# A change to a kernel

A Trainium2 kernel in raw Bass. Each change is traced through the code before it is run; then its result is given, and at the end why.

## The inputs

From the reference program:

~~~python
D_MODEL = 1024
BATCH = 1
SEQ = 256
DEPTH = 4
N_MIXERS = 3
N_RET_LAYERS = (DEPTH + 2) // 3
N_CONV_LAYERS = (DEPTH + 1) // 3
N_ATTN_LAYERS = DEPTH // 3
RET_QK_DIM = 256
RET_HEADS = D_MODEL // RET_QK_DIM
RET_V_DIM = 2 * RET_QK_DIM
RET_CHUNK = 128
RET_ROPE_BASE = 10000.0
RET_QK_WIDTH = RET_HEADS * RET_QK_DIM
RET_V_WIDTH = RET_HEADS * RET_V_DIM
RET_IN_WIDTH = 2 * RET_QK_WIDTH + 2 * RET_V_WIDTH
CONV_WIDTH = 31
CONV_PAD = (CONV_WIDTH - 1) // 2
ATTN_HEAD_DIM = 64
ATTN_HEADS = D_MODEL // ATTN_HEAD_DIM
DILATION_GROUPS = ((128, 1), (512, 4), (2048, 16))
N_ATTN_GROUPS = len(DILATION_GROUPS)
ATTN_IN_WIDTH = N_ATTN_GROUPS * 3 * ATTN_HEADS * ATTN_HEAD_DIM
ROPE_THETA = 500000.0
ROT_DIM = ATTN_HEAD_DIM // 4
FFN_HIDDEN = -(-8 * D_MODEL // (3 * 256)) * 256
RMS_EPS = 1e-6
LN_EPS = 1e-5
MASK_VALUE = -1e30
DEPTH_2 = 2
N_META = 16
EPS = 1e-6
A_HEADS = 4
A_WIDTH = D_MODEL
A_HEAD_DIM = A_WIDTH // A_HEADS
A_CHUNK = 64
B_WIDTH = D_MODEL
B_BLOCKS = 8
def setup_inputs(seed=0):
    out = dict(first_inputs(seed))
    for name, value in second_inputs(seed + 1).items():
        if name != "x":
            out[name + "_2"] = value
    return out
def setup_inputs(seed=0):
    import zlib
    import numpy as np
    out = dict(_drawn_inputs(seed))
    spreads = {}
    factors = {'mlstm_norm_2': 4.501,
     'lru_conv_b_2': 8.0,
     'lru_b_r_2': 200.0,
     'lru_b_i_2': 64.0,
     'c_lambda_2': 8.0,
     'c_subln_2': 20.739,
     'norm_mlp_2': 2.836,
     'lru_w_r_2': 3.277}
    for name, (base, spread) in spreads.items():
        noise = np.random.default_rng([zlib.crc32(name.encode()), seed]).standard_normal(out[name].shape)
        drawn = base * np.exp(spread * noise) if base else spread * noise
        out[name] = __import__('jax').numpy.asarray(drawn.astype(out[name].dtype))
    for name, factor in factors.items():
        out[name] = (out[name] * factor).astype(out[name].dtype)
    return out
~~~

## The kernel

This version passes the check below. Parts that the changes do not touch are left out, as marked.

~~~python
from contextlib import ExitStack
import math
import concourse.bass as bass
from concourse import mybir
import numpy as np
F32 = mybir.dt.float32
F32R = mybir.dt.float32r
ALU = mybir.AluOpType
ACT = mybir.ActivationFunctionType
AX = mybir.AxisListType.X
P = 128
D = 1024
DC = D // P
S1 = 256
META = 16
# ... lines 16 to 18 left out
RET_HEADS, RET_QK, RET_V = 4, 256, 512
# ... lines 20 to 37 left out
SLOTS = 4
SUB = 4
SUBS = 4
SLOT_TILES = 11
class Phase:
    def __init__(self, name, units, tiles=8, upo=1, pairs=False, body=0):
        self.name, self.units, self.tiles, self.upo, self.pairs = name, units, tiles, upo, pairs
        self.outs = units // upo
        self.body = body or max(SLOTS, 2 * upo)
        self.slots = next(n for n in (4, 3) if self.body % n == 0)
        self.sps = -(-tiles // SUB)
        self.subs = next(n for n in (4, 6) if self.body * self.sps % n == 0)
def plan():
    seq = []
    for layer in range(DEPTH):
# ... lines 53 to 64 left out
    loads, split = [0] * SLOTS, [0] * SLOTS
    for ph, after in zip(seq, seq[1:] + [None]):
        ph.out0, ph.pair0, ph.sub0, ph.after = out, pair, sub, after
        ph.chunkwise = ph.name.startswith("ffn_in")
        if after:
            after.before = ph
        ph.loads0, ph.split0 = list(loads), list(split)
# ... lines 72 to 82 left out
    first, second = {}, {}
# ... lines 84 to 87 left out
    half = 8
# ... lines 89 to 135 left out
        return np.ascontiguousarray(np.concatenate(list(parts.values()), 1), dtype=np.float32), where
# ... lines 137 to 150 left out
def build(nc, dram, out, const_at):
    at_a, at_b, at_c = const_at
    phases = plan()
    ph = {x.name: x for x in phases}
    with ExitStack() as ctx:
# ... lines 156 to 162 left out
        w_hi = [sbr(f"weights_hi{s}", [P, SUB, P]) for s in range(SUBS)]
        w_lo = [sbr(f"weights_lo{s}", [P, SUB, P]) for s in range(SUBS)]
# ... lines 165 to 178 left out
        rstd = sb("rstd", [P, S2])
# ... lines 180 to 187 left out
        PS = ctx.enter_context(nc.psum_tensor("acc", [P, 8, 512], F32))
# ... lines 189 to 193 left out
        proj1 = chunks(arena, 0, 48, S1)
        proj1_r = chunks(arena_r, 0, 48, S1)
# ... lines 196 to 203 left out
        part = chunks(arena, 24576, 2, S2)
# ... lines 205 to 214 left out
        ident, mean, ones, swap = const("ident"), const("mean"), const("ones"), const("swap")
# ... lines 216 to 224 left out
        split_ready = sem("split_ready")
        sub_multiplied = sem("sub_multiplied")
# ... lines 227 to 231 left out
        scaled = sem("post_scaled")
        out_evacuated = sem("out_evacuated")
# ... lines 234 to 237 left out
        squares_ready = sem("squares_ready")
        sum_ready = sem("sum_ready")
        rstd_ready = sem("rstd_ready")
# ... lines 241 to 249 left out
        FREE_BANKS, FREE_PAIRS, FREE_SUBS = 4, 2, 4
        def multiplied(phase, units):
            return units * phase.sps + (FREE_SUBS + phase.sub0)
        def evacuated(phase, n=None):
            return FREE_BANKS + phase.out0 + (phase.outs if n is None else n)
# ... lines 255 to 262 left out
        def spread(row, n):
            return row.unsqueeze(1).to_broadcast((row.shape[0], n, row.shape[1]))
# ... lines 265 to 267 left out
        ret_decay = region(arena, 64 * S1, RET_HEADS, 512)
        ret_p = region(arena, 72 * S1, 2, 512)
        ret_exp = region(arena, 72 * S1, 4, 512)
        ret_sq = region(arena, 76 * S1, 4, S1)
        ret_o = region(arena, 80 * S1, 4, S1)
        ret_hi = [proj1_r[:, 32 + n, :] for n in range(16)]
        ret_lo = [proj1_r[:, (2 * (n // 4) + n % 2) + (8 if n % 4 >= 2 else 0), :] for n in range(16)]
# ... lines 275 to 330 left out
        lam_s = chunks(arena, 64 * S2, 1, 2 * C_QK + 8)[:, 0, :]
        neg_lam = small[:, 30:31]
        subln = small[:, 31:32]
# ... lines 334 to 340 stand in the diff
        ab_sem = sems("ab_", "gate_sums log_in log_ready rows_ready floor_in floor_ready turned cols_ready v_turned "
                             "v_ready run_ready shifted w_ready scores_ready p_ready num_ready den_abs h_ready "
                             "squares_ready sum_ready rstd_ready mixed")
# ... lines 344 to 346 left out
        att_rounded, c_scaled, c_rounded = sem("att_rounded"), sem("c_output_scaled"), sem("c_output_rounded")
        c_sem = sems("c_", "lam_in lam_exp rotated roped v_staged v_turned v_ready scores_ready max_ready p_ready "
                           "pd_ready p_turned pt_ready o_ready squares_ready sum_ready rstd_ready mixed")
# ... lines 350 to 355 stand in the diff
        @block.sync
        def _(sp):
# ... lines 358 to 361 left out
            def load(phase, slot, unit):
                n = phase.tiles * P
                sp.dma_start(raw[slot][:, 0:phase.tiles, :].rearrange("p k f -> p (k f)"),
                             dram[phase.name][unit, :, 0:n]).then_inc(weights_loaded[slot], 16)
            for phase in phases:
                for s in range(phase.slots):
                    if phase.split0[s]:
                        sp.wait_ge(split_ready, phase.split0[s])
                    load(phase, s, s)
                with sp.Fori(1, phase.units // phase.slots) as i:
                    for s in range(phase.slots):
                        sp.wait_ge(split_ready, i * (phase.slots * phase.sps) + (phase.sub0 + (s - phase.slots + 1) * phase.sps))
# ... lines 374 to 397 left out
        def _(pe):
            def product(acc, hi, lo, src, first, last):
                src_hi, src_lo = src
                nc.tensor.matmul(acc, hi, src_hi, start=first, stop=False)
                nc.tensor.matmul(acc, hi, src_lo, start=False, stop=False)
                return nc.tensor.matmul(acc, lo, src_hi, start=False, stop=last)
            def multiply(phase, i, u, acc, src, ready=None):
                for k in range(phase.tiles):
                    kk = (u % phase.upo) * phase.tiles + k
                    sub = u * phase.sps + k // SUB
                    if k % SUB == 0:
                        pe.wait_ge(split_ready, i * (phase.body * phase.sps) + (phase.sub0 + sub + 1))
                    if ready:
                        pe.wait_ge(*ready(kk))
                    last = product(acc, w_hi[sub % phase.subs][:, k % SUB, :], w_lo[sub % phase.subs][:, k % SUB, :], src(kk),
# ... lines 413 to 422 stand in the diff
                            if u % 2 == 0:
                                pe.wait_ge(free, i * (body // 2) + (first_free + u // 2))
# ... lines 425 to 433 stand in the diff
                    pe.wait_ge(squares_ready, first + c + 1)
                    nc.tensor.matmul(PS[:, 4, 0:n], mean, sq[:, c % 4, 0:n], start=(c == 0), stop=(c == DC - 1))\
                        .then_inc(square_summed, 1)
            def post_sum(k, n, phase=None):
                chunks_added = DC if phase is None else DC - 1
# ... lines 439 to 443 left out
                last.then_inc(sum_ready, 1)
            def gated_pairs(phase, layer, src, ready):
                first = DC * (2 * layer + 1)
                for c in range(DC):
                    pe.wait_ge(split_ready, phase.sub0 + c + 1)
# ... lines 449 to 452 left out
                    last.then_inc(sub_multiplied, 1)
                def turn(i, again):
                    for u in range(phase.body):
# ... lines 456 to 460 left out
                        if not again and u == 0:
                            pe.wait_ge(square_summed, FREE_SQUARES + first + DC)
                            nc.tensor.matmul(PS[:, 3, 0:S1], mean, square_sum, start=True, stop=True).then_inc(mean_ready, 1)
# ... lines 464 to 502 stand in the diff
                    for u in range(phase.body):
                        g = u // 4
                        if u % 4 == 0:
                            pe.wait_ge(out_evacuated, i * (2 * groups) + (FREE_BANKS + phase.out0 + 2 * g - 2))
                        for s in range(phase.sps):
                            k = (u % 4) * phase.sps + s
                            sub = u * phase.sps + s
                            pe.wait_ge(split_ready, i * (phase.body * phase.sps) + (phase.sub0 + sub + 1))
# ... lines 511 to 513 left out
                            for t in range(2):
                                acc = PS[:, 2 * g + t, :]
# ... lines 516 to 519 left out
                            last.then_inc(sub_multiplied, 1)
            def conv(src, ready):
                C = conv_sem
# ... lines 523 to 553 left out
            def attention(src, ready):
# ... lines 555 to 570 left out
                def scores(i, it):
                    if it == 0:
                        pe.wait_ge(A["roped"], i * 3)
                    tile = slice(it * P, (it + 1) * P)
                    for g, (keys, at) in enumerate(((slice(0, S1), 0), (tile, S1), (tile, S1 + P))):
                        for e in range(2):
                            rows = slice(64 * e, 64 * e + 64)
                            last = nc.tensor.matmul(PS[:, 2 + 2 * it + e, at:at + keys.stop - keys.start],
                                                    att_q[rows, g, tile], att_k[rows, g, keys], start=True, stop=True)
                    last.then_inc(A["scores_ready"], 1)
# ... lines 581 to 774 left out
                                nc.tensor.matmul(PS[:, 5, 0:S2], mean, c_sq, start=True, stop=True).then_inc(A["sum_ready"], 1)
# ... lines 776 to 799 left out
            pe.sem_inc(sub_multiplied, FREE_SUBS)
# ... lines 801 to 804 left out
            def hidden(hi, lo, name):
                return (lambda k: (hi[:, k, :], lo[:, k, :])), (lambda k: (part_lo, hidden0[name] + k + 1))
            for layer in range(DEPTH):
                norm_sum(4 * layer, S1)
                src, ready = normed(2 * layer, S1)
                if layer % 3 == 0:
# ... lines 811 to 820 stand in the diff
                                  lambda k: (conv_sem["split"], k + 1))
                else:
                    attention(src, ready)
                    dense_outputs(ph["att_out"], lambda k: (att_hi[:, k, :], att_lo[:, k, :]), S1,
# ... lines 825 to 853 left out
        def _(act):
            chain = [0]
            def step(ins):
                chain[0] += 1
                ins.then_inc(act_chain, 1)
                act.wait_ge(act_chain, chain[0])
            def split_part(phase, i, u, j):
                slot = u % phase.slots
                n = min(SUB, phase.tiles - j * SUB)
                sub = u * phase.sps + j
                if j == 0:
                    act.wait_ge(weights_loaded[slot], i * (16 * phase.body // phase.slots)
                                + 16 * (phase.loads0[slot] + u // phase.slots + 1))
                act.wait_ge(sub_multiplied, i * (phase.body * phase.sps) + (phase.sub0 + sub + 1))
                nc.scalar.activation(w_hi[sub % phase.subs][:, 0:n, :], raw[slot][:, j * SUB:j * SUB + n, :], ACT.Copy)\
                    .then_inc(hi_ready, 1)
# ... lines 870 to 878 stand in the diff
                for u in range(phase.body):
                    if u + 1 < phase.body:
                        split(phase, turns - 1, u + 1)
                    elif phase.after:
# ... lines 883 to 886 left out
            def wait_unit(phase, i, u):
                act.wait_ge(sub_multiplied, i * (phase.body * phase.sps) + multiplied(phase, u + 1))
            def evacuate(phase, dst, n, func=ACT.Copy):
                def unit(i, u):
                    wait_unit(phase, i, u)
                    nc.scalar.activation(dst[:, i * phase.body + u, 0:n], PS[:, u % SLOTS, 0:n], func).then_inc(out_evacuated, 1)
                stream(phase, unit)
            def evacuate_values(j, phase):
                groups = phase.body // 4
                def unit(i, u):
                    g = u // 4
                    if j == 0 and u % 4 == 1:
                        act.wait_ge(ret_sem["exponent_ready"], 4)
                        nc.scalar.activation(ret_decay[:, i * groups + g, :], ret_exp[:, i * groups + g, :], ACT.Exp)\
                            .then_inc(ret_sem["decay_ready"], 1)
# ... lines 902 to 904 left out
                    act.wait_ge(ret_sem["roped"], 8 * j + 8)
                    for t in range(2):
# ... lines 907 to 927 stand in the diff
                    for u in range(phase.body):
                        if u + 1 < phase.body or not last:
                            split(phase, i, u + 1)
                        elif phase.after:
# ... lines 932 to 941 left out
            def square_h(k, phase, scaled_by=None, number=0):
                per = phase.body // phase.upo
                def unit(i, u):
                    if u % phase.upo < phase.upo - 1:
                        return
                    o = u // phase.upo
                    act.wait_ge(out_evacuated, i * per + evacuated(phase, o + 1))
                    act.wait_ge(y_added, i * per + (FREE_SQUARES - per + DC * post_index(k) + o + 1))
                    nc.scalar.activation(sq[:, o, :], h[:, i * per + o, :], ACT.Square).then_inc(y_squared, 1)
                    if scaled_by:
                        weight, col = scaled_by
                        nc.scalar.activation(xn_hi[S2][:, :, :][:, bass.ds(i * per + o, 1), :].rearrange("p c t -> p (c t)"),
                                             h[:, i * per + o, :], ACT.Copy,
                                             scale=param(weight, col, DC)[:, bass.ds(i * per + o, 1)]).then_inc(xh_ready, 1)
# ... lines 956 to 987 left out
            def gated_pairs(phase, layer):
# ... lines 989 to 991 left out
                def rounded(i, q, slot):
                    act.wait_ge(pair_done, i * 2 + (FREE_PAIRS + phase.pair0 + q + 1))
                    nc.scalar.activation(hid_hi[:, i * 2 + q, :], ffn_part[:, slot, :], ACT.Copy).then_inc(part_hi, 1)
# ... lines 995 to 1006 left out
                turns = phase.units // phase.body
# ... lines 1008 to 1024 left out
                turn(turns - 1, phase.after)
                rounded(turns - 1, 1, 1)
            def decay():
# ... lines 1028 to 1046 stand in the diff
                    q = u // 2
                    if u % 2 == 0:
                        wait_unit(phase, i, u)
                        nc.scalar.activation(silu[:, q, 0:S1], PS[:, u, 0:S1], ACT.Sigmoid,
                                             bias=param("conv_b_in", DC, DC)[:, bass.ds(i * 2 + q, 1)]).then_inc(gate_ready, 1)
# ... lines 1052 to 1058 left out
            def conv():
                C = conv_sem
                act.wait_ge(C["centered"], 1)
                nc.scalar.activation(conv_sq[:, :, :], conv_acc[:, :, :], ACT.Square).then_inc(C["squares_ready"], 1)
# ... lines 1063 to 1066 left out
                for c in range(DC):
                    nc.scalar.activation(conv_mix[:, c, :], conv_sq[:, c, :], ACT.Silu, bias=param("conv_ln_b", c),
                                         scale=param("conv_ln_g", c)).then_inc(C["mixed"], 1)
            def attention():
# ... lines 1071 to 1073 left out
                def exp(i, u):
                    act.wait_ge(A["max_ready"], i * 4 + (u - 3))
                    nc.scalar.activation(att_p[:, u % 2, :], att_s[:, u % 2, :], ACT.Exp, bias=att_max[:, u % 2, 1:2],
                                         scale=0.125, accum_out=att_den[:, u % 2:u % 2 + 1]).then_inc(A["p_ready"], 1)
                def scale_o(i, u):
# ... lines 1079 to 1081 left out
                    nc.scalar.activation(att_o[:, it, e * 64:(e + 1) * 64], PS[:, 7, S1 + u * 64:S1 + (u + 1) * 64], ACT.Copy,
                                         scale=att_rden[:, u % 2:u % 2 + 1]).then_inc(A["o_scaled"], 1)
# ... lines 1084 to 1187 left out
                def unit(i, u):
                    wait_unit(phase, i, u)
                    act.wait_ge(part_ready, i * phase.body + (hidden0[phase.name] - DEPTH * FFN + u + 1))
                    nc.scalar.activation(silu[:, u % 2, :], PS[:, u % SLOTS, 0:S2], ACT.Relu).then_inc(out_evacuated, 1)
# ... lines 1192 to 1254 left out
            for layer in range(DEPTH):
                if layer == 0:
                    step(nc.scalar.activation(lg, param("decay", 0, 16), ACT.Exp))
                    nc.scalar.activation(lg, lg, ACT.Ln, bias=one, scale=-1.0).then_inc(ret_sem["lg_ready"], 1)
# ... lines 1259 to 1262 left out
                if layer % 3 == 0:
                    j = layer // 3
                    evacuate(ph[f"ret_qk{layer}"], proj1, S1)
                    evacuate_values(j, ph[f"ret_v{layer}"])
# ... lines 1267 to 1274 stand in the diff
                    exp_tables()
                    conv()
                    exp_tables()
                    evacuate_y(4 * layer + 1, ph["conv_out"], bias="conv_b_out")
# ... lines 1279 to 1313 left out
        def _(dve):
            chain = [0]
            def step(ins):
                chain[0] += 1
                ins.then_inc(dve_chain, 1)
                dve.wait_ge(dve_chain, chain[0])
            stt = nc.vector.scalar_tensor_tensor
            def split_part(phase, i, u, j):
                slot = u % phase.slots
                n = min(SUB, phase.tiles - j * SUB)
                sub = u * phase.sps + j
                dve.wait_ge(hi_ready, i * (phase.body * phase.sps) + (phase.sub0 + sub + 1))
                nc.vector.tensor_tensor(w_lo[sub % phase.subs][:, 0:n, :], raw[slot][:, j * SUB:j * SUB + n, :],
                                        w_hi[sub % phase.subs][:, 0:n, :].bitcast(F32), ALU.subtract).then_inc(split_ready, 1)
# ... lines 1328 to 1336 stand in the diff
                            unit(i, u)
                for u in range(phase.body):
                    if u + 1 < phase.body:
                        split(phase, turns - 1, u + 1)
# ... lines 1341 to 1346 left out
            def wait_unit(phase, i, u):
                dve.wait_ge(sub_multiplied, i * (phase.body * phase.sps) + multiplied(phase, u + 1))
            def pre_norm(k, number, src, n, weight, col, residues=False):
                dve.wait_ge(rstd_ready, k + 1)
                def rest(c):
                    dve.wait_ge(xh_ready, DC * number + c + 1)
                    nc.vector.tensor_tensor(xn_lo[n][:, c, :], xt[:, c % 4, 0:n], xn_hi[n][:, c, :].bitcast(F32), ALU.subtract)\
                        .then_inc(x_split, 1)
                for c in range(DC):
                    if c >= 4:
                        dve.wait_ge(x_split, DC * number + c - 3)
                    out, value, scale = xt[:, c % 4, 0:n], src[:, c, 0:n], rstd[:, 0:n]
                    if residues:
                        out, value, scale = in_residues(out), by_residue(value), by_residue(scale)
# ... lines 1361 to 1365 left out
            def stream_late(phase, unit):
                turns = phase.units // phase.body
                def turn(i, first, last=False):
                    for u in range(phase.body):
# ... lines 1370 to 1375 left out
                        elif not first:
                            unit(i - 1, phase.body - 1)
                turn(0, True)
                with dve.Fori(1, turns - 1) as i:
# ... lines 1380 to 1386 stand in the diff
                if k >= 16 or k % 4 == 1:
                    step(nc.vector.memset(ssum[:, 0:n], 0.0))
                def output(i, u):
                    if u % phase.upo < phase.upo - 1:
# ... lines 1391 to 1394 left out
                    if unit:
                        unit(i, u)
                    dve.wait_ge(y_squared, i * per + (DC * post_index(k) + o + 1))
                    dve.wait_ge(y_added, i * per + (FREE_SQUARES + DC * post_index(k) + o))
# ... lines 1399 to 1405 stand in the diff
                def scale(c):
                    stt(y[:, c, 0:S1], y[:, c, 0:S1], param("norm_w", col + c), rstd[:, 0:S1], ALU.mult, ALU.mult).then_inc(scaled, 1)
                def rest(c):
                    dve.wait_ge(xh_ready, DC * number + c + 1)
                    stt(xn_lo[S1][:, c, :], x[:, c, :], param("norm_w", col + DC + c), xn_hi[S1][:, c, :].bitcast(F32),
                        ALU.mult, ALU.subtract).then_inc(x_split, 1)
                def add(c):
                    dve.wait_ge(scaled, posts + c + 1)
                    nc.vector.tensor_tensor(x[:, c, :], x[:, c, :], y[:, c, 0:S1], ALU.add).then_inc(x_ready, 1)
                split_part(phase, 0, 1, 1)
                dve.wait_ge(rstd_ready, k + 1)
# ... lines 1417 to 1438 left out
            def add_to_h(k, phase, scaled_by=None, number=0, factor=False):
                banks = SLOTS if phase.upo == 1 else 2
                per = phase.body // phase.upo
                def unit(i, u):
# ... lines 1443 to 1454 left out
                def rest(i, u):
                    o = u // phase.upo
                    m = i * per + o
                    weight, col = scaled_by
                    dve.wait_ge(xh_ready, i * per + (DC * number + o + 1))
                    stt(xn_lo[S2][:, bass.ds(m, 1), :].rearrange("p c t -> p (c t)"), h[:, m, :],
                        param(weight, col, DC)[:, bass.ds(m, 1)],
                        xn_hi[S2][:, bass.ds(m, 1), :].rearrange("p c t -> p (c t)").bitcast(F32), ALU.mult, ALU.subtract)\
                        .then_inc(x_split, 1)
# ... lines 1464 to 1468 left out
            def gated_pairs(phase, layer):
# ... lines 1470 to 1474 left out
                def rest(i, q, slot):
                    m = i * 2 + q
                    dve.wait_ge(part_hi, i * 2 + (FFN * layer + q + 1))
                    nc.vector.tensor_tensor(hid_lo[:, m, :], ffn_part[:, slot, :], hid_hi[:, m, :].bitcast(F32), ALU.subtract)\
                        .then_inc(part_lo, 1)
# ... lines 1480 to 1526 left out
            def square_relu(phase):
                first = hidden0[phase.name]
                def unit(i, u):
                    dve.wait_ge(out_evacuated, i * phase.body + evacuated(phase, u + 1))
                    nc.vector.tensor_tensor(part[:, u % 2, :], silu[:, u % 2, :], silu[:, u % 2, :], ALU.mult).then_inc(part_ready, 1)
                    dve.wait_ge(part_ready, i * phase.body + (first - DEPTH * FFN + u + 3))
                    m = i * phase.body + u
                    split_hidden(mlp_hi[:, m, :], mlp_lo[:, m, :], part[:, u % 2, :], i * phase.body, u, first)
                stream(phase, unit)
            def exponents(j):
                after, before = const("after"), const("before")
# ... lines 1538 to 1546 left out
            def rotate(j, phase):
                R = ret_sem
# ... lines 1549 to 1553 left out
                def begin(m, parity):
# ... lines 1555 to 1559 left out
                def end(m, parity):
                    x1, x2, t = parts(m, parity)
                    nc.vector.tensor_tensor(t[:, 2, :], x2, cos, ALU.mult).then_inc(R["half_rotated"], 1)
                    dve.wait_ge(R["half_rotated"], m * 2 + (16 * j + 2))
                    nc.vector.tensor_tensor(x1, t[:, 0, :], t[:, 1, :], ALU.subtract)
                    nc.vector.tensor_tensor(x2, t[:, 2, :], t[:, 3, :], ALU.add).then_inc(R["roped"], 1)
# ... lines 1566 to 1574 left out
                turns = phase.units // phase.body
                turn(0, True)
                with dve.Fori(1, turns - 1) as i:
                    turn(i, False)
# ... lines 1579 to 1612 stand in the diff
                mine = range(PE_TAPS, CONV_TAPS)
                half = len(mine) // 2
                def product(i, q):
                    u = 2 * q + 1
                    wait_unit(phase, i, u)
                    dve.wait_ge(gate_ready, i * 2 + (phase.pair0 + q + 1))
                    stt(conv_u[:, i * 2 + q, CONV_PAD:CONV_PAD + S1], PS[:, u, 0:S1],
                        param("conv_b_in", 0, DC)[:, bass.ds(i * 2 + q, 1)], silu[:, q, 0:S1], ALU.add, ALU.mult).then_inc(pair_done, 1)
                def taps(m, parity, numbers):
                    dve.wait_ge(pair_done, m + (FREE_PAIRS + phase.pair0 + 1))
                    for n in numbers:
                        w = param("conv_w_dw", 0, DC * CONV_TAPS)[:, bass.ds(m * CONV_TAPS + mine[n], 1)]
                        u = conv_u[:, m, mine[n]:mine[n] + S1]
                        acc = conv_odd[:, parity, :] if n % 2 else conv_acc[:, m, :]
# ... lines 1627 to 1654 left out
                turns = phase.units // phase.body
# ... lines 1656 to 1670 left out
                nc.vector.tensor_tensor(conv_sq, conv_acc, spread(rstd[:, 0:S1], DC), ALU.mult).then_inc(C["scaled"], 1)
# ... lines 1672 to 1794 left out
                def gated(hd):
                    for c in range(2):
                        last = nc.vector.tensor_tensor(ab_hh[:, c, :], ab_den[:, 1, :], PS[:, 3 + c, 0:S2], ALU.mult)
                    step(last)
                    nc.vector.tensor_tensor(ab_hh, ab_hh, proj2[:, 24 + 2 * hd:26 + 2 * hd, :], ALU.mult).then_inc(A["h_ready"], 1)
# ... lines 1800 to 1930 left out
                    nc.vector.tensor_tensor(c_k, c_k, c_t[:, 1, :], ALU.add).then_inc(A["roped"], 1)
# ... lines 1932 to 1999 left out
            def final_norm():
                dve.wait_ge(rstd_ready, 21)
                for c in range(DC):
                    stt(y[:, c, :], h[:, c, :], param("norm_final", c), rstd[:, :], ALU.mult, ALU.mult).then_inc(final_ready, 1)
# ... lines 2004 to 2009 left out
            stt(lam_t[:, 0, :], lam, -1.0, lam, ALU.mult, ALU.min).then_inc(lru_sem["lam_ready"], 1)
            for layer in range(DEPTH):
                j = layer // 3
                if layer == 0:
                    exponents(0)
                    split(phases[0], 0, 0)
                pre_norm(4 * layer, 2 * layer, x, S1, "norm_w", (4 * layer) * DC, layer % 3 == 2)
# ... lines 2017 to 2025 stand in the diff
                else:
                    attention()
                    sum_squares(4 * layer + 1, ph["att_out"], S1)
# ... lines 2029 to 2047 left out
def kernel(**inputs):
# ... lines 2049 to 2053 left out
    def units(w, halves=1):
        k, m = w.shape
        t = k // P // halves
        return np.ascontiguousarray(w.reshape(halves, t, P, m // P, P).transpose(3, 0, 2, 1, 4).reshape(m // P * halves, P, t * P))
    def interleaved(w):
# ... lines 2059 to 2064 stand in the diff
    (const_a, at_a), (const_b, at_b), (const_c, at_c) = constants()
    arrays = {"const_a": const_a, "const_b": const_b, "const_c": const_c}
    arrays["x"] = np.ascontiguousarray(a["x"][0].T.reshape(DC, P, S1).transpose(1, 0, 2))
    arrays["meta"] = np.ascontiguousarray(a["meta_tokens_2"].T.reshape(DC, P, META).transpose(1, 0, 2))
    for layer in range(DEPTH):
        j = layer // 3
        if layer % 3 == 0:
            u = units(a["ret_w_in"][j])
            arrays[f"ret_qk{layer}"] = np.ascontiguousarray(u[:16])
# ... lines 2074 to 2080 stand in the diff
            arrays["conv_out"] = units(a["conv_w_out"][0])
        else:
            u = units(a["attn_w_in"][0]).reshape(3, 3, DC, P, D)
# ... lines 2084 to 2099 left out
    for layer in range(2):
# ... lines 2101 to 2128 left out
~~~

## The check

Each version is built for the chip and then run in the instruction-level simulator with its race detector on. The run must end, and the outputs must be finite and agree with the reference within bounds. A version can fail by a data race, a semaphore race, a deadlock, NaN or inf, wrong values, a read of memory that it has not written, or a refusal by the build. The simulator fills memory that was never written with NaN and refuses most reads of bytes that still belong to an earlier tile. The race detector takes semaphore waits and drains, with what follows from them, as order. Queue order serves between TensorE's matmuls and transposes, except in the row-tile case below; on another engine it does not order a compute instruction's write after an earlier compute instruction's read, whatever the distance. It also counts as data races, when nothing orders them, two engines on one PSUM bank and 32-partition quadrant, reads included; two matmuls from different row tiles of one tiling mode into one bank and quadrant; and two Pool instructions in which different Q7 cores both read or both write the same 16 partitions, the cores being counted from each operand's start partition. A wait on an engine's compute instruction covers its earlier compute instructions. Most reads of SBUF or PSUM bytes last written under another tensor's name are refused, padding included.

## Change 1, to the kernel above

~~~diff
--- before.py
+++ after.py
@@ -334,7 +334,7 @@
         def sems(prefix, names):
             return {n: sem(prefix + n) for n in names.split()}
         ret_sem = sems("ret_", "lg_ready exponent_ready decay_ready half_rotated roped scores_ready p_ready "
-                               "o_ready squares_ready sum_ready rstd_ready gated split")
+                               "o_ready squares_ready squares_added sum_ready rstd_ready gated scaled rounded split")
         conv_sem = sems("conv_", "diag_ready taps_summed tapped folded acc_ready mean_ready centered squares_ready var_ready rstd_ready scaled mixed split")
         att_sem = sems("att_", "rotated roped v_staged v_turned v_ready scores_ready max_ready p_ready den_ready "
                                "p_turned pt_ready o_ready o_scaled o_turned mixed")
@@ -350,6 +350,8 @@
         FREE_SQUARES = 4
         hidden0 = {f"ffn_in{n}": FFN * n for n in range(DEPTH)}
         hidden0.update({f"mlp_in{n}": DEPTH * FFN + MLP * n for n in range(2)})
+        def ret_split(j, k):
+            return 7 * j + (k // 4 + 1 if k < 12 else k - 8)
         def post_index(k):
             return k // 2 if k < 16 else k - 9
         block = ctx.enter_context(nc.Block())
@@ -413,10 +415,10 @@
                                    kk == 0, kk == phase.upo * phase.tiles - 1)
                     if k % SUB == SUB - 1 or k == phase.tiles - 1:
                         last.then_inc(sub_multiplied, 1)
-            def dense(phase, src, n, free, first_free, ready):
+            def dense(phase, src, n, free, first_free, ready, begin=0):
                 body = phase.body
                 banks = SLOTS if phase.upo == 1 else 2
-                with pe.Fori(0, phase.units // body) as i:
+                with pe.Fori(begin, phase.units // body) as i:
                     for u in range(body):
                         o = u // phase.upo
                         if phase.pairs:
@@ -425,9 +427,9 @@
                         elif u % phase.upo == 0:
                             pe.wait_ge(free, i * (body // phase.upo) + (first_free + o))
                         multiply(phase, i, u, PS[:, o % banks, 0:n], src, ready if u < phase.upo else None)
-            def dense_outputs(phase, src, n, ready):
+            def dense_outputs(phase, src, n, ready, begin=0):
                 banks = SLOTS if phase.upo == 1 else 2
-                dense(phase, src, n, out_evacuated, FREE_BANKS + phase.out0 - banks + 1, ready)
+                dense(phase, src, n, out_evacuated, FREE_BANKS + phase.out0 - banks + 1, ready, begin)
             def norm_sum(k, n):
                 first = DC * (k // 2)
                 for c in range(DC):
@@ -464,39 +466,61 @@
                 turn(1, False)
                 with pe.Fori(2, phase.units // phase.body) as i:
                     turn(i, True)
+            def ret_scores(j, hd):
+                pe.wait_ge(ret_sem["roped"], 8 * j + 8)
+                acc = PS[:, 4 + hd % 2, :]
+                for kt in range(2):
+                    for c in range(2):
+                        last = nc.tensor.matmul(acc[:, kt * S1:(kt + 1) * S1],
+                                                proj1[:, 8 + 2 * hd + c, kt * P:(kt + 1) * P], proj1[:, 2 * hd + c, :],
+                                                start=(c == 0), stop=(c == 1))
+                last.then_inc(ret_sem["scores_ready"], 1)
             def retention(j, layer):
-                g_end = evacuated(ph[f"ret_g{layer}"])
                 R = ret_sem
-                pe.wait_ge(R["roped"], 8 * j + 8)
-                pe.wait_ge(out_evacuated, g_end)
-                def scores(hd):
-                    acc = PS[:, 4 + hd % 2, :]
-                    for kt in range(2):
-                        for c in range(2):
-                            last = nc.tensor.matmul(acc[:, kt * S1:(kt + 1) * S1],
-                                                    proj1[:, 8 + 2 * hd + c, kt * P:(kt + 1) * P], proj1[:, 2 * hd + c, :],
-                                                    start=(c == 0), stop=(c == 1))
-                    last.then_inc(R["scores_ready"], 1)
-                scores(0)
-                for hd in range(RET_HEADS):
-                    n = 4 * j + hd
-                    pe.wait_ge(R["p_ready"], n + 1)
-                    if hd >= 2:
-                        pe.wait_ge(R["gated"], n - 1)
+                phase = ph[f"ret_out{layer}"]
+                pe.wait_ge(out_evacuated, evacuated(phase, 0))
+                def weigh(hd, half):
                     first = 6 if hd % 2 == 0 else 2
-                    for e in range(4):
+                    for e in range(2 * half, 2 * half + 2):
                         acc = PS[:, first + e // 2, (e % 2) * S1:(e % 2 + 1) * S1]
                         for kt in range(2):
                             last = nc.tensor.matmul(acc, ret_v[:, kt, hd * RET_V + e * P:hd * RET_V + (e + 1) * P],
                                                     ret_p[:, hd % 2, kt * S1:(kt + 1) * S1], start=(kt == 0), stop=(kt == 1))
-                    last.then_inc(R["o_ready"], 1)
-                    if hd + 1 < RET_HEADS:
-                        scores(hd + 1)
-                    pe.wait_ge(R["squares_ready"], n + 1)
-                    for e in range(4):
-                        last = nc.tensor.matmul(PS[:, hd % 2, 0:S1], mean, ret_sq[:, e, :], start=(e == 0), stop=(e == 3))
+                    if half:
+                        last.then_inc(R["o_ready"], 1)
+                def mean_square(hd):
+                    pe.wait_ge(R["squares_added"], 4 * j + hd + 1)
+                    for e in range(2):
+                        last = nc.tensor.matmul(PS[:, hd % 2, 0:S1], mean, ret_sq[:, e, :], start=(e == 0), stop=(e == 1))
                     last.then_inc(R["sum_ready"], 1)
-                pe.wait_ge(R["gated"], 4 * j + 3)
+                def part_output(sub, o, quarter):
+                    pe.wait_ge(split_ready, phase.sub0 + sub + 1)
+                    for k in range(SUB):
+                        pe.wait_ge(R["split"], ret_split(j, SUB * quarter + k))
+                        last = product(PS[:, 4 + o, 0:S1], w_hi[sub % phase.subs][:, k, :], w_lo[sub % phase.subs][:, k, :],
+                                       (ret_hi[SUB * quarter + k], ret_lo[SUB * quarter + k]),
+                                       quarter == k == 0, quarter == SUB - 1 and k == SUB - 1)
+                    last.then_inc(sub_multiplied, 1)
+                for hd in range(RET_HEADS):
+                    pe.wait_ge(R["p_ready"], 4 * j + hd + 1)
+                    if hd >= 2:
+                        pe.wait_ge(R["gated"], 4 * j + hd - 1)
+                        pe.wait_ge(R["squares_ready"], 4 * j + hd - 1)
+                    weigh(hd, 0)
+                    if hd:
+                        mean_square(hd - 1)
+                    weigh(hd, 1)
+                    if hd + 2 < RET_HEADS:
+                        ret_scores(j, hd + 2)
+                part_output(0, 0, 0)
+                part_output(1, 0, 1)
+                mean_square(RET_HEADS - 1)
+                part_output(2, 1, 0)
+                part_output(3, 1, 1)
+                part_output(4, 0, 2)
+                part_output(5, 1, 2)
+                part_output(6, 0, 3)
+                part_output(7, 1, 3)
             def ret_values(phase, src):
                 groups = phase.body // 4
                 with pe.Fori(0, phase.units // phase.body) as i:
@@ -811,10 +835,12 @@
                     j = layer // 3
                     dense_outputs(ph[f"ret_qk{layer}"], src, S1, ready)
                     ret_values(ph[f"ret_v{layer}"], src)
+                    ret_scores(j, 0)
+                    ret_scores(j, 1)
                     dense_outputs(ph[f"ret_g{layer}"], src, S1, ready)
                     retention(j, layer)
                     dense_outputs(ph[f"ret_out{layer}"], lambda k: (ret_hi[k], ret_lo[k]), S1,
-                                  lambda k: (ret_sem["split"], 4 * j + k // 4 + 1))
+                                  lambda k: (ret_sem["split"], ret_split(j, k)), 1)
                 elif layer % 3 == 1:
                     conv(src, ready)
                     dense_outputs(ph["conv_out"], lambda k: (conv_hi[:, k, :], conv_lo[:, k, :]), S1,
@@ -870,9 +896,9 @@
             def split(phase, i, u):
                 for j in range(phase.sps):
                     split_part(phase, i, u, j)
-            def stream(phase, unit):
+            def stream(phase, unit, begin=0):
                 turns = phase.units // phase.body
-                with act.Fori(0, turns - 1) as i:
+                with act.Fori(begin, turns - 1) as i:
                     for u in range(phase.body):
                         split(phase, i, u + 1)
                         unit(i, u)
@@ -907,21 +933,28 @@
                         nc.scalar.activation(ret_v_heads[:, t, i * groups + g, :], PS[:, 2 * g + t, :], ACT.Copy)\
                             .then_inc(out_evacuated, 1)
                 stream(phase, unit)
-            def evacuate_y(k, phase, bias=None):
+            def evacuate_y(k, phase, bias=None, ahead=False):
                 banks = SLOTS if phase.upo == 1 else 2
                 per = phase.body // phase.upo
-                def unit(i, u):
+                def unit(i, u, first_bank=0):
                     if u % phase.upo < phase.upo - 1:
                         return
                     o = u // phase.upo
-                    acc = PS[:, o % banks, 0:S1]
+                    acc = PS[:, first_bank + o % banks, 0:S1]
                     extra = {} if bias is None else {"bias": param(bias, 0, DC)[:, bass.ds(i * per + o, 1)]}
-                    wait_unit(phase, i, u)
+                    if first_bank:
+                        act.wait_ge(sub_multiplied, multiplied(phase, phase.body) + o - 1)
+                    else:
+                        wait_unit(phase, i, u)
                     act.wait_ge(y_added, i * per + (FREE_SQUARES - per + DC * post_index(k) + o + 1))
                     nc.scalar.activation(sq[:, o, 0:S1], acc, ACT.Square, **extra).then_inc(y_squared, 1)
                     nc.scalar.activation(y[:, i * per + o, 0:S1], acc, ACT.Copy if bias is None else ACT.Identity, **extra)\
                         .then_inc(out_evacuated, 1)
-                stream(phase, unit)
+                if ahead:
+                    split(phase, 1, 0)
+                    unit(0, 1, 4)
+                    unit(0, 3, 4)
+                stream(phase, unit, 1 if ahead else 0)
             def stream_late(phase, unit):
                 turns = phase.units // phase.body
                 def turn(i, first, last=False):
@@ -1028,19 +1061,35 @@
                 for hd in range(RET_HEADS):
                     act.wait_ge(ret_sem["exponent_ready"], 4 + hd + 1)
                     nc.scalar.activation(ret_decay[:, hd, :], ret_exp[:, hd, :], ACT.Exp).then_inc(ret_sem["decay_ready"], 1)
-            def retention(j):
+            def retention(j, phase):
                 R = ret_sem
+                def rounded(hd, e=None):
+                    before = 7 * j + hd
+                    act.wait_ge(R["scaled"], before + (e or 0) + 1)
+                    part = slice(0, 4) if e is None else slice(e, e + 1)
+                    nc.scalar.activation(proj1_r[:, 32 + 4 * hd:36 + 4 * hd, :][:, part, :], ret_o[:, part, :], ACT.Copy)\
+                        .then_inc(R["rounded"], 1)
                 for hd in range(RET_HEADS):
                     n = 4 * j + hd
                     first = 6 if hd % 2 == 0 else 2
                     act.wait_ge(R["o_ready"], n + 1)
                     nc.scalar.activation(ret_sq[:, :, :], PS[:, first:first + 2, :].rearrange("p b (e t) -> p (b e) t", t=S1),
                                          ACT.Square).then_inc(R["squares_ready"], 1)
+                    if hd:
+                        rounded(hd - 1)
+                    if hd == 3:
+                        split_part(phase, 0, 2, 0)
                     act.wait_ge(R["sum_ready"], n + 1)
                     step(nc.scalar.activation(lnv[:, 0:S1], PS[:, hd % 2, 0:S1], ACT.Ln, bias=rms_eps, scale=float(D) / RET_V))
-                    if hd >= 1:
-                        act.wait_ge(R["gated"], n)
                     nc.scalar.activation(rstd[:, 0:S1], lnv[:, 0:S1], ACT.Exp, scale=-0.5).then_inc(R["rstd_ready"], 1)
+                    if hd == 1:
+                        split(phase, 0, 1)
+                rounded(3, 0)
+                rounded(3, 1)
+                split_part(phase, 0, 2, 1)
+                rounded(3, 2)
+                rounded(3, 3)
+                split(phase, 0, 3)
             def conv_in(phase):
                 C = conv_sem
                 def unit(i, u):
@@ -1267,8 +1316,8 @@
                     nc.scalar.preload_act_table(ACT.Silu)
                     evacuate(ph[f"ret_g{layer}"], proj1[:, 32:48, :], S1, ACT.Silu)
                     exp_tables()
-                    retention(j)
-                    evacuate_y(4 * layer + 1, ph[f"ret_out{layer}"])
+                    retention(j, ph[f"ret_out{layer}"])
+                    evacuate_y(4 * layer + 1, ph[f"ret_out{layer}"], ahead=True)
                 elif layer % 3 == 1:
                     nc.scalar.preload_act_table(ACT.Sigmoid)
                     conv_in(ph["conv_in"])
@@ -1328,9 +1377,9 @@
             def split(phase, i, u):
                 for j in range(phase.sps):
                     split_part(phase, i, u, j)
-            def stream(phase, unit=None):
+            def stream(phase, unit=None, begin=0):
                 turns = phase.units // phase.body
-                with dve.Fori(0, turns - 1) as i:
+                with dve.Fori(begin, turns - 1) as i:
                     for u in range(phase.body):
                         split(phase, i, u + 1)
                         if unit:
@@ -1380,7 +1429,7 @@
                     turn(i, False)
                 turn(turns - 1, False, True)
                 unit(turns - 1, phase.body - 1)
-            def sum_squares(k, phase, n, unit=None, rest=None, late=False):
+            def sum_squares(k, phase, n, unit=None, rest=None, late=False, ahead=False):
                 per = phase.body // phase.upo
                 if post_index(k):
                     dve.wait_ge(sum_ready, post_index(k))
@@ -1399,7 +1448,15 @@
                     nc.vector.tensor_tensor(ssum[:, 0:n], ssum[:, 0:n], sq[:, o, 0:n], ALU.add).then_inc(y_added, 1)
                     if rest:
                         rest(i, u)
-                (stream_late if late and phase.upo > 1 else stream)(phase, output)
+                if ahead:
+                    split(phase, 1, 0)
+                    output(0, 1)
+                    output(0, 3)
+                    stream(phase, output, 1)
+                elif late and phase.upo > 1:
+                    stream_late(phase, output)
+                else:
+                    stream(phase, output)
             def split_residual(layer, phase):
                 k, number = 4 * layer + 1, 2 * layer + 1
                 posts, col = DC * (2 * layer), (4 * layer + 1) * DC
@@ -1579,34 +1636,67 @@
                 turn(turns - 1, False, phase.after)
                 end(2 * RET_HEADS - 1, 1)
                 dve.wait_ge(R["roped"], 8 * j + 8)
+            def decayed(j, hd):
+                dve.wait_ge(ret_sem["decay_ready"], 4 * j + 4)
+                dve.wait_ge(ret_sem["scores_ready"], 4 * j + hd + 1)
+                stt(ret_p[:, hd % 2, :], PS[:, 4 + hd % 2, :], RET_QK ** -0.5, ret_decay[:, hd, :], ALU.mult, ALU.mult)\
+                    .then_inc(ret_sem["p_ready"], 1)
             def retention(j, layer):
                 R = ret_sem
-                dve.wait_ge(R["decay_ready"], 4 * j + 4)
-                def decayed(hd):
-                    dve.wait_ge(R["scores_ready"], 4 * j + hd + 1)
-                    if hd >= 2:
-                        dve.wait_ge(R["o_ready"], 4 * j + hd - 1)
-                    stt(ret_p[:, hd % 2, :], PS[:, 4 + hd % 2, :], RET_QK ** -0.5, ret_decay[:, hd, :], ALU.mult, ALU.mult)\
-                        .then_inc(R["p_ready"], 1)
-                dve.wait_ge(out_evacuated, evacuated(ph[f"ret_g{layer}"]))
-                decayed(0)
-                for hd in range(RET_HEADS):
-                    if hd + 1 < RET_HEADS:
-                        decayed(hd + 1)
+                phase = ph[f"ret_out{layer}"]
+                first_split = 7 * j
+                def gated(hd):
                     first = 6 if hd % 2 == 0 else 2
+                    dve.wait_ge(R["o_ready"], 4 * j + hd + 1)
+                    g = proj1[:, 32 + 4 * hd:36 + 4 * hd, :]
+                    nc.vector.tensor_tensor(g, g, PS[:, first:first + 2, :].rearrange("p b (e t) -> p (b e) t", t=S1), ALU.mult)\
+                        .then_inc(R["gated"], 1)
+                def added(hd):
+                    dve.wait_ge(R["squares_ready"], 4 * j + hd + 1)
+                    nc.vector.tensor_tensor(ret_sq[:, 0:2, :], ret_sq[:, 0:2, :], ret_sq[:, 2:4, :], ALU.add)\
+                        .then_inc(R["squares_added"], 1)
+                def scale(hd, e=None):
+                    part = slice(0, 4) if e is None else slice(e, e + 1)
+                    dve.wait_ge(R["gated"], 4 * j + hd + 1)
                     dve.wait_ge(R["rstd_ready"], 4 * j + hd + 1)
-                    g = proj1[:, 32 + 4 * hd:36 + 4 * hd, :]
-                    step(nc.vector.tensor_tensor(g, g, spread(rstd[:, 0:S1], 4), ALU.mult))
-                    nc.vector.tensor_tensor(ret_o, g, PS[:, first:first + 2, :].rearrange("p b (e t) -> p (b e) t", t=S1), ALU.mult)\
-                        .then_inc(R["gated"], 1)
-                    dve.wait_ge(R["gated"], 4 * j + hd + 1)
-                    hi = proj1_r[:, 32 + 4 * hd:36 + 4 * hd, :]
-                    step(nc.vector.tensor_copy(hi, ret_o))
+                    nc.vector.tensor_tensor(ret_o[:, part, :], proj1[:, 32 + 4 * hd:36 + 4 * hd, :][:, part, :],
+                                            spread(rstd[:, 0:S1], part.stop - part.start), ALU.mult).then_inc(R["scaled"], 1)
+                def rest(hd, e):
+                    lo = proj1_r[:, 8 * (e // 2) + 2 * hd + e % 2, :]
+                    return nc.vector.tensor_tensor(lo, ret_o[:, e, :], proj1[:, 32 + 4 * hd + e, :], ALU.subtract)
+                def rest_of_head(hd):
+                    dve.wait_ge(R["rounded"], first_split + hd + 1)
                     for n in range(2):
                         last = nc.vector.tensor_tensor(proj1_r[:, 8 * n + 2 * hd:8 * n + 2 * hd + 2, :], ret_o[:, 2 * n:2 * n + 2, :],
-                                                       hi[:, 2 * n:2 * n + 2, :].bitcast(F32), ALU.subtract)
+                                                       proj1[:, 32 + 4 * hd + 2 * n:34 + 4 * hd + 2 * n, :], ALU.subtract)
                     last.then_inc(R["split"], 1)
-                    dve.wait_ge(R["split"], 4 * j + hd + 1)
+                    dve.wait_ge(R["split"], first_split + hd + 1)
+                def rest_of_chunk(e):
+                    dve.wait_ge(R["rounded"], first_split + 3 + e + 1)
+                    rest(3, e).then_inc(R["split"], 1)
+                dve.wait_ge(out_evacuated, evacuated(phase, 0))
+                for hd in range(RET_HEADS):
+                    gated(hd)
+                    added(hd)
+                    if hd + 2 < RET_HEADS:
+                        decayed(j, hd + 2)
+                    if hd:
+                        rest_of_head(hd - 1)
+                    if hd < 3:
+                        scale(hd)
+                    if hd == 1:
+                        split(phase, 0, 1)
+                split_part(phase, 0, 2, 0)
+                scale(3, 0)
+                scale(3, 1)
+                rest_of_chunk(0)
+                split_part(phase, 0, 2, 1)
+                scale(3, 2)
+                rest_of_chunk(1)
+                scale(3, 3)
+                rest_of_chunk(2)
+                rest_of_chunk(3)
+                split(phase, 0, 3)
             def conv():
                 C = conv_sem
                 phase = ph["conv_in"]
@@ -2017,9 +2107,11 @@
                 if layer % 3 == 0:
                     rotate(j, ph[f"ret_qk{layer}"])
                     stream(ph[f"ret_v{layer}"])
+                    decayed(j, 0)
+                    decayed(j, 1)
                     stream(ph[f"ret_g{layer}"])
                     retention(j, layer)
-                    sum_squares(4 * layer + 1, ph[f"ret_out{layer}"], S1)
+                    sum_squares(4 * layer + 1, ph[f"ret_out{layer}"], S1, ahead=True)
                 elif layer % 3 == 1:
                     conv()
                     sum_squares(4 * layer + 1, ph["conv_out"], S1)
@@ -2059,6 +2151,11 @@
         u = units(w)
         n = u.shape[0] // 2
         return np.ascontiguousarray(np.stack([u[:n], u[n:]], 1).reshape(u.shape))
+    def by_heads(u):
+        quarters = u[:4].reshape(2, 2, P, 2, 4 * P).transpose(0, 1, 3, 2, 4).reshape(2, 4, P, 4 * P)
+        pairs = [(quarters[0, 0], quarters[0, 1]), (quarters[1, 0], quarters[1, 1]),
+                 (quarters[0, 2], quarters[1, 2]), (quarters[0, 3], quarters[1, 3])]
+        return np.concatenate([np.stack([np.concatenate(p, 1) for p in pairs]), u[4:]])
     def chunkwise(u):
         first = u[:4].reshape(4, P, DC, P).transpose(2, 1, 0, 3).reshape(4, 2, P, 4 * P)
         return np.concatenate([first.transpose(0, 2, 1, 3).reshape(4, P, DC * P), u[4:]])
@@ -2074,7 +2171,7 @@
             values = a["ret_w_in"][j][:, 2 * D:2 * D + RET_HEADS * RET_V].reshape(DC // 2, 2, P, RET_HEADS, RET_V)
             arrays[f"ret_v{layer}"] = np.ascontiguousarray(values.transpose(3, 0, 2, 1, 4).reshape(16, P, D))
             arrays[f"ret_g{layer}"] = np.ascontiguousarray(u[32:])
-            arrays[f"ret_out{layer}"] = units(a["ret_w_out"][j], 2)
+            arrays[f"ret_out{layer}"] = by_heads(units(a["ret_w_out"][j], 2))
         elif layer % 3 == 1:
             w = a["conv_w_in"][0]
             arrays["conv_in"] = interleaved(np.concatenate([w[:, D:], w[:, :D]], 1))
~~~

### Trace

1. Hunks in order.
- `ret_sem` gains squares_added, scaled and rounded.
- `ret_split(j,k)` is new.
- `dense`, `dense_outputs` and both `stream` helpers take `begin`.
- PE: `ret_scores` moves out (banks 4 and 5). `retention` gains `weigh` (banks 6/7 or 2/3), `mean_square` (banks 0/1) and `part_output` (banks 4/5).
- PE main: heads 0 and 1 are scored before ret_g, and ret_out starts at turn 1.
- ACT: `evacuate_y` gains `first_bank` and `ahead`. `retention` gains `rounded` and early splits, and its `gated` wait goes.
- DVE: `sum_squares` gains `ahead`. `decayed` moves ahead of ret_g. `retention` is rewritten as gated, added, scale and rest.
- Host: `by_heads` reorders the first four ret_out units.

2. `ret_split` counts. DVE increments `split` once for each of heads 0..2 and once per chunk of head 3, seven per j. k=0 gives 7j+1, k=11 gives 7j+3, k=12 gives 7j+4, k=15 gives 7j+7. `scaled` and `rounded` use the same seven: `before + (e or 0) + 1` gives 7j+hd+1 for heads and 7j+4..7 for chunks. These agree.

3. Does the lo data land where `ret_lo` looks? For n=12+e the list gives 6 + e%2, plus 8 if e>=2. `rest(3,e)` writes `8 * (e // 2) + 2 * hd + e % 2`, which is the same. These chunks held q and k of head hd. `decayed` waited on that head's `scores_ready` before any `rest_of_head(hd)`, so the PE reads are finished.

4. Early scores. `ret_scores(j,0)` and `(j,1)` write banks 4 and 5 while ret_g uses `o % banks`, banks 0..3. Use of banks by ret_v depends on `phase.body`, whose value is left out. The wait `FREE_BANKS + phase.out0 + 2 * g - 2` leaves one group of two banks outstanding, consistent with two groups on banks 0..3. Head 2 reuses bank 4 after PE waited `p_ready` 4j+1, and head 3 reuses bank 5 after 4j+2. `decayed(j,2)` rewrites `ret_p[:,0]` after DVE's `gated(0)` waited `o_ready` 4j+1, so the reads by `weigh(0)` are complete.

5. `ret_p` shares bytes with `ret_exp` (both begin at 72*S1). `decayed` waits `decay_ready` 4j+4, so all four exponent reads are over. `ret_sq` covers `ret_exp` rows 2 and 3. ACT's first write of it waits `o_ready`, which follows `p_ready` and so `decay_ready`. Closed.

6. Removed wait `act.wait_ge(R["gated"], n)` before the `rstd` write. It protected DVE's read of the previous head's rstd. ACT at hd=1 now runs `rounded(0)` first, which waits `scaled` 7j+1, the read of rstd by `scale(0)`. The same holds at hd=2 and 3. The `lnv` rewrite is ordered too, as `scale(hd-1)` waited `rstd_ready`.

7. What else did the old DVE code order? It waited `rstd_ready` 4j+hd+1 before reading the weighted sums in PSUM. That increment came after ACT's Square of the same banks, through `squares_ready` and `sum_ready`. Now `gated(hd)` has only `dve.wait_ge(R["o_ready"], 4 * j + hd + 1)`, then reads `PS[:, first:first + 2, :]`.

8. The ACT side for the same head: `act.wait_ge(R["o_ready"], n + 1)`, then `nc.scalar.activation(ret_sq[:, :, :], PS[:, first:first + 2, :]...` with Square. Take j=0, hd=0: first is 6. When PE's `weigh(0, 1)` raises `o_ready` to 1, both engines may start on banks 6 and 7, all 128 partitions. Is there another link? DVE reaches `squares_ready` only in `added(0)`, issued after `gated(0)`. ACT waits on nothing DVE produces after `gated(0)` until `rounded(0)`, issued after the Square. Neither order is forced.

9. Middle trip, hd=1, banks 2 and 3. ACT before its Square has passed `sum_ready` 4j+1, and DVE before `gated(1)` has passed `squares_ready` 4j+1; both concern head 0 only. For head 3, DVE's preceding `rest_of_head(1)` and `scale(2)` concern older heads as well. All four heads leave the pair of reads unordered.

10. Is read against read harmless? The Trainium skill's PSUM page says that ScalarE and VectorE reading one bank and quadrant together raises PSUM_COLLISION, and that colliding reads mostly return wrong data. The stated check counts two engines on one bank and quadrant as a data race, reads included. The suspicion stands.

11. `ret_sq` afterwards: DVE `added` waits `squares_ready` and adds in place at equal addresses. PE waits `squares_added`. ACT's next Square follows `sum_ready`. Clean.

12. `ret_o`: `scale(hd)` rewrites it after `rest_of_head(hd-1)` waited both `rounded` and `split`. The chunks of head 3 are disjoint. DVE reads the rounded values as `proj1[...]` although ACT wrote them as `proj1_r[...]`. How `arena_r` is made is left out, so this place cannot be settled.

13. Deadlock: ACT's `split_part(phase,0,2,0)` at hd=3 needs sub 0 multiplied. PE's `part_output(0,0,0)` needs `split` 7j+1, given by DVE at hd=1. `part_output(1,0,1)` needs 7j+2, given at hd=2, and both come before `mean_square(3)`. `mean_square(3)` needs `added(3)`, which has only ACT's Square in front of it. The split of unit 2 part 1 needs sub 1. Unit 3 needs subs 2 and 3, which depend on rounded heads already queued. No cycle appears.

14. Host order: PE consumes output 0 quarters 0,1, output 1 quarters 0,1, then quarter 2 of outputs 0 and 1, then quarter 3 of both. `pairs` lists exactly that. The early evacuation waits `multiplied(phase, 4) + o - 1`: 7 subs done for output 0 and 8 for output 1, matching `part_output(6,0,3)` and `(7,1,3)`.

15. Forecast: counts, weight order and progress hold up. The certain fault is the unordered pair of PSUM reads by ACT Square and DVE `gated` on banks 6/7 and 2/3, released by one `o_ready`. It is met at head 0 of layer 0, before any later output. The name question in step 12 is only possible, and comes later. The race detector should report a data race, a PSUM bank conflict.

Verdict before the run: it fails with a data race (chance of passing: 4 in 100).

### Result

The version failed with a data race.

~~~text
PsumBankConflict: PSUM bank conflict (core 0): Activation READ(acc) and the earlier DVE READ(acc) both use PSUM bank 6, partitions 0-31, and nothing orders them: the earlier instruction is DVE instruction #174 and engine Activation is only synchronized with DVE instructions through #171.
Prior Instruction I-15909 : DVE TensorTensor wait:S[ret_o_ready]>=1 out=[dt.float32@arena_49_set+8192:[[25376, 128], [1, 1024]]] in=[dt.float32@arena_49_set+8192:[[25376, 128], [1, 1024]], dt.float32@acc_set+3072:[[4096, 128], [1, 1024]]] op=AluOpType.mult  update:S[ret_gated]++1
Current Instruction I-10708 : ACT Activation wait:S[ret_o_ready]>=1 out=[dt.float32@arena_49_set+19456:[[25376, 128], [1, 1024]]] in=[dt.float32@acc_set+3072:[[4096, 128], [1, 1024]], 0, 1, 0] func=ActivationFunctionType.Square  update:S[ret_squares_ready]++1
~~~

## Why change 1 failed

Another version passed the same check. Against the failing version:

~~~diff
--- before.py
+++ after.py
@@ -505,7 +505,6 @@
                     pe.wait_ge(R["p_ready"], 4 * j + hd + 1)
                     if hd >= 2:
                         pe.wait_ge(R["gated"], 4 * j + hd - 1)
-                        pe.wait_ge(R["squares_ready"], 4 * j + hd - 1)
                     weigh(hd, 0)
                     if hd:
                         mean_square(hd - 1)
@@ -1647,7 +1646,7 @@
                 first_split = 7 * j
                 def gated(hd):
                     first = 6 if hd % 2 == 0 else 2
-                    dve.wait_ge(R["o_ready"], 4 * j + hd + 1)
+                    dve.wait_ge(R["squares_ready"], 4 * j + hd + 1)
                     g = proj1[:, 32 + 4 * hd:36 + 4 * hd, :]
                     nc.vector.tensor_tensor(g, g, PS[:, first:first + 2, :].rearrange("p b (e t) -> p (b e) t", t=S1), ALU.mult)\
                         .then_inc(R["gated"], 1)
@@ -1663,12 +1662,12 @@
                                             spread(rstd[:, 0:S1], part.stop - part.start), ALU.mult).then_inc(R["scaled"], 1)
                 def rest(hd, e):
                     lo = proj1_r[:, 8 * (e // 2) + 2 * hd + e % 2, :]
-                    return nc.vector.tensor_tensor(lo, ret_o[:, e, :], proj1[:, 32 + 4 * hd + e, :], ALU.subtract)
+                    return nc.vector.tensor_tensor(lo, ret_o[:, e, :], proj1_r[:, 32 + 4 * hd + e, :].bitcast(F32), ALU.subtract)
                 def rest_of_head(hd):
                     dve.wait_ge(R["rounded"], first_split + hd + 1)
                     for n in range(2):
                         last = nc.vector.tensor_tensor(proj1_r[:, 8 * n + 2 * hd:8 * n + 2 * hd + 2, :], ret_o[:, 2 * n:2 * n + 2, :],
-                                                       proj1[:, 32 + 4 * hd + 2 * n:34 + 4 * hd + 2 * n, :], ALU.subtract)
+                                                       proj1_r[:, 32 + 4 * hd + 2 * n:34 + 4 * hd + 2 * n, :].bitcast(F32), ALU.subtract)
                     last.then_inc(R["split"], 1)
                     dve.wait_ge(R["split"], first_split + hd + 1)
                 def rest_of_chunk(e):
@@ -1676,8 +1675,8 @@
                     rest(3, e).then_inc(R["split"], 1)
                 dve.wait_ge(out_evacuated, evacuated(phase, 0))
                 for hd in range(RET_HEADS):
+                    added(hd)
                     gated(hd)
-                    added(hd)
                     if hd + 2 < RET_HEADS:
                         decayed(j, hd + 2)
                     if hd:
~~~

The new `gated(hd)` waits only `dve.wait_ge(R["o_ready"], 4 * j + hd + 1)` before multiplying `PS[:, first:first + 2, :]`. ACT's Square of the same banks also waits only `o_ready`, at `n + 1`. With j=0 and hd=0, `first` is 6 and both waits are `>=1`, so one increment from PE releases both readers. DVE waits on `squares_ready` only afterwards, in `added(0)`. ACT waits on DVE's later work only after its Square: first through `sum_ready`, which PE raises after DVE's `squares_added`, and then in `rounded(0)`. The message names this pair, I-15909 and I-10708, on bank 6.

In the kernel before the change DVE read these sums after `rstd_ready`. ACT raises that after its Square, by way of `squares_ready` and PE's `sum_ready`.

The deciding rule is that two engines may not be on one PSUM bank and quadrant unordered, reads included. The stated check, the message and the Trainium skill's PSUM page all give it.

The repair makes `gated` wait `squares_ready` at `4 * j + hd + 1`, so the Square is complete first: a cure, not a silenced check. PE's own `squares_ready` wait can then go, because `gated` now implies it.

A chip would be harmed whenever the reads overlap: the page reports PSUM_COLLISION and mostly wrong data for colliding ScalarE and VectorE reads. This kernel was not run on a chip.

The trace in hindsight. Steps 7 to 10 decided it, and the message names the same pair at head 0. Step 8 is false in "ACT waits on nothing DVE produces after `gated(0)` until `rounded(0)`": ACT's `sum_ready` wait for head 0 comes first, and it rests on `squares_added` from DVE's `added(0)`, issued after `gated(0)`. That wait also follows the Square, so it orders neither read before the other and the step's conclusion holds. Step 13 is false in "which has only ACT's Square in front of it": on DVE, `added(3)` also stands behind `gated(3)` with its `o_ready` wait, and behind `rest_of_head(1)` and `scale(2)`. None of these closes a cycle, so its conclusion holds on the printed lines. Step 12 left open the `proj1` reads of values written through `proj1_r`, because the making of `arena_r` is left out. This result does not settle that doubt; the passing version lacks the access, reading `proj1_r[...].bitcast(F32)` instead. Step 4 rested partly on the unprinted body of ret_v. The pass, with those scores kept, shows no conflict there in the simulator.

To carry over. When a change moves a PSUM read ahead of the late wait that used to guard it, check whether another engine reads the same bank on the same producer semaphore. Two reads still need an order between them.
